# A change to a kernel

A Trainium2 kernel in Tile for eight cores. Each change is traced through the code before it is run; then its result is given, and at the end why.

## The inputs

From the reference program:

~~~python
D_MODEL = 1024
BATCH = 1
SEQ = 512
DEPTH = 1
POOL_WINDOWS = (2, 4, 8, 16)
POOL_GROUPS = len(POOL_WINDOWS)
POOL_WIDTH = D_MODEL
POOL_GROUP = POOL_WIDTH // POOL_GROUPS
SGU_CHUNK = 128
SGU_WIDTH = D_MODEL
SGU_HEADS = 8
SGU_HEAD_DIM = SGU_WIDTH // SGU_HEADS
N_BRANCHES = 2
IN_WIDTH = POOL_WIDTH + 2 * SGU_WIDTH + N_BRANCHES * D_MODEL
D_FF = 2816
CONV_WIDTH = 3
PLE_DIM = 256
EPS = 1e-6
kernel_name = "hybrid_pool_sgu_convffn_ple"
_drawn_inputs = setup_float32
def setup_float32(seed: int = 0) -> dict:
    key = jax.random.key(0)
    ks = jax.random.split(key, 24)
    f32 = jnp.float32
    L, D = DEPTH, D_MODEL
    def nrm(k, shape, scale):
        return jax.random.normal(k, shape, f32) * scale
    def gain(k, shape):
        return 1.0 + 0.05 * jax.random.normal(k, shape, f32)
    return {
        "x": nrm(ks[0], (BATCH, SEQ, D), 1.0),
        "p": nrm(ks[1], (DEPTH, BATCH, SEQ, PLE_DIM), 1.0),
        "mix_norm": gain(ks[2], (L, D)),
        "w_in": nrm(ks[3], (L, D, IN_WIDTH), D ** -0.5),
        "w_pool": nrm(ks[4], (L, POOL_GROUPS, POOL_GROUP, POOL_GROUP), POOL_GROUP ** -0.5),
        "pool_scale": gain(ks[5], (L, POOL_WIDTH)),
        "sgu_norm": gain(ks[6], (L, SGU_WIDTH)),
        "w_spatial": nrm(ks[7], (L, SGU_HEADS, SGU_CHUNK, SGU_CHUNK), 0.5 * SGU_CHUNK ** -0.5),
        "b_spatial": gain(ks[8], (L, SGU_HEADS, SGU_CHUNK)),
        "w_branch_a": nrm(ks[9], (L, POOL_WIDTH, D), POOL_WIDTH ** -0.5),
        "w_branch_b": nrm(ks[10], (L, SGU_WIDTH, D), SGU_WIDTH ** -0.5),
        "w_out": nrm(ks[11], (L, D, D), D ** -0.5),
        "ffn_norm": gain(ks[12], (L, D)),
        "w_up": nrm(ks[13], (L, D, 2 * D_FF), D ** -0.5),
        "conv_w": nrm(ks[14], (L, CONV_WIDTH, 2 * D_FF), CONV_WIDTH ** -0.5),
        "conv_b": nrm(ks[15], (L, 2 * D_FF), 0.02),
        "w_down": nrm(ks[16], (L, D_FF, D), D_FF ** -0.5),
        "ple_norm": gain(ks[17], (L, D)),
        "w_ple_gate": nrm(ks[18], (L, D, D), D ** -0.5),
        "w_ple": nrm(ks[19], (L, PLE_DIM, D), PLE_DIM ** -0.5),
        "final_norm": gain(ks[20], (D,)),
    }
def setup_float32(seed=0):
    import zlib
    import numpy as np
    out = dict(_drawn_inputs(seed))
    spreads = {}
    factors = {'sgu_norm': 22.593,
     'b_spatial': 3.796,
     'conv_b': 4.319,
     'ple_norm': 74.622,
     'pool_scale': 4.297,
     'ffn_norm': 3.277}
    for name, (base, spread) in spreads.items():
        noise = np.random.default_rng([zlib.crc32(name.encode()), seed]).standard_normal(out[name].shape)
        drawn = base * np.exp(spread * noise) if base else spread * noise
        out[name] = __import__('jax').numpy.asarray(drawn.astype(out[name].dtype))
    for name, factor in factors.items():
        out[name] = (out[name] * factor).astype(out[name].dtype)
    return out
def setup_inputs():
    return {k: jnp.asarray(v).astype(jnp.bfloat16) for k, v in setup_float32(0).items()}
~~~

## The kernel

This version passes the check below. Parts that the changes do not touch are left out, as marked.

~~~python
from contextlib import ExitStack
import numpy as np
import ml_dtypes
from concourse import mybir
import concourse.bass as bass
from concourse.libnrt import logical_to_physical_core_id, get_dma_mask_from_physical, PhysicalAddress
ALL = ("core_a", "core_b", "hbm")
def input_shard_spec():
    pair = ("core_a", "core_b")
    return {
        "x": (None, "hbm", None),
        "p": (None, None, ALL, None),
        "w_pool": (None, pair, None, None),
        "pool_scale": (None, pair),
        "sgu_norm": (None, pair),
        "w_spatial": (None, pair, None, None),
        "b_spatial": (None, pair, None),
        "w_branch_a": (None, None, "hbm"),
        "w_branch_b": (None, None, "hbm"),
        "w_out": (None, None, "hbm"),
        "w_down": (None, ALL, None),
    }
# ... lines 23 to 42 left out
def kernel(tc, ins, outs):
    nc = tc.nc
    bf = mybir.dt.bfloat16
    f32 = mybir.dt.float32
    i32 = mybir.dt.int32
    AF = mybir.ActivationFunctionType
    OP = mybir.AluOpType
    AX = mybir.AxisListType
    G = [list(range(8))]
    ds = bass.ds
    EPS = 1e-6
    tab_d = nc.inline_tensor(core_tables(), name="core_tab")
    id_d = nc.inline_tensor(np.eye(128, dtype=ml_dtypes.bfloat16), name="ident_tab")
    with tc.sbuf_pool(name="sb", bufs=1) as sb, tc.psum_pool(name="ps", bufs=8) as ps, ExitStack() as stack:
        def T(shape, dt, name, tag=None, bufs=None):
            return sb.tile(shape, dt, name=name, tag=tag or name, bufs=bufs)
        def P(shape, dt, name):
            return ps.tile(shape, dt, name=name, tag="bank")
# ... lines 61 to 68 left out
        drcv = [T([128, 8, 2, 64], bf, "drcv%d" % i) for i in range(4)]
        oall = T([64, 8, 1024], bf, "oall")
        received = [xh, xo, vall, rab, grc, *mp, *xall, s1all, *drcv, oall]
        cc = stack.enter_context(tc.collective(replica_groups=G, shared_outs=[t[:] for t in received], sems=len(received)))
        sems = list(cc.sems)
        stack.enter_context(tc.manual_schedule())
        def arms():
            for arm in tc.SwitchCoreId([mybir.EngineType.Pool], n=512):
                lg = arm.logical
                def send(out, in_, recv, to):
                    dst = logical_to_physical_core_id((lg - lg % 8 + to) % 128, arm.node_id_4, trn_type="TRN2")
                    mask = get_dma_mask_from_physical(arm.pa.phys, dst)
                    cc.remote_dma(out, in_, remote_sem=recv, pid=PhysicalAddress.from_phys(dst).pnc,
                                  routing_id=arm.pa.rid, dma_engine_mask=mask)
                    return bin(mask).count("1")
                yield lg % 8, send
        def to_partner(out, in_):
            recv = sems.pop()
            for me, send in arms():
                n = send(out, in_, recv, me ^ 1)
            return lambda: cc.wait_inc(recv, n, acquire=[out])
        def bcast(out, in_, **pattern):
            recv = sems.pop()
            inc = cc.remote_dma_broadcast_einops(out, in_, remote_sem=recv, **pattern)
            return lambda: cc.wait_inc(recv, inc, acquire=[out])
        def after(load, inst):
            tc.add_manual_dep(load.ins, inst.ins.name,
                              mybir.DependencyInfo(mybir.DependencyClass.Sync, mybir.DependencyReason.DATA),
                              reason="load order")
            return load
        xs = T([128, 2, 1024], bf, "xs")
        ident = T([128, 128], bf, "ident")
# ... lines 101 to 106 left out
        pid = nc.sync.partition_id()
# ... lines 108 to 110 left out
        wp = T([128, 8, 256], bf, "wp")
# ... lines 112 to 115 left out
        w_gate_v = ins["w_in"][0].rearrange("(k p) (s h c) -> p k s h c", p=128, s=5, h=2)
        tab = T([128, 296], bf, "tab")
        wpool = T([128, 2, 256], bf, "wpool")
        for w, off in ((wv, 2048), (wp, 0), (wu, 1024)):
            nc.sync.dma_start(out=w[:], in_=w_in_v[:, :, ds(off + tg * 256, 256)])
        nc.sync.dma_start(out=tab[:], in_=tab_d[ds(pid, 1), :, :].rearrange("a p c -> p (a c)"))
        nc.sync.dma_start(out=wpool[:], in_=ins["w_pool"][0, 0].rearrange("(i p) c -> p i c", p=128))
        ws = T([128, 2, 128], bf, "ws")
        nc.gpsimd.dma_start(out=ws[:], in_=ins["w_spatial"][0].rearrange("h t s -> t h s"))
# ... lines 125 to 129 left out
        nc.gpsimd.affine_select(out=tril[:], in_=tril[:], compare_op=OP.is_ge, fill=0.0, base=0,
                                pattern=[[1, 128]], channel_multiplier=-1)
        recv = sems.pop()
        for me, send in arms():
            g, a = me // 2, me % 2
            rows = xs[(g % 2) * 64:(g % 2) * 64 + 64, g // 2, :]
            n = send(xh[:], xs[112:128, 1, :], recv, me ^ 1)
            n += send(xo[a * 64:(a + 1) * 64, :], rows[:, (1 - a) * 512:(2 - a) * 512], recv, me ^ 1)
            n += send(xo[a * 64:(a + 1) * 64, :], rows[:, a * 512:(a + 1) * 512], recv, me)
        cc.wait_inc(recv, n, acquire=[xh[:], xo[:]])
        vrow = T([28, 128], bf, "vrow")
        for i, n in enumerate(("ffn_norm", "ple_norm", "final_norm")):
# ... lines 142 to 148 left out
        ones = T([128, 128], bf, "ones")
# ... lines 150 to 153 left out
        nc.vector.memset(epst[:], EPS)
        def warm(n, w=128):
            q = P([128, 128], f32, "warm")
            for _ in range(n):
                nc.tensor.matmul(q[:, 0:w], lhsT=ones[:], rhs=ones[:, 0:w], start=True, stop=True)
        def rsqrt_steps(out, x, tag):
            sh = list(x.shape)
            a = T(sh, f32, tag + "_a")
            b = T(sh, f32, tag + "_b")
            v = nc.vector
            yield v.tensor_scalar(a[:].bitcast(i32), x[:].bitcast(i32), 1, None, op0=OP.logical_shift_right)
            yield v.tensor_scalar(out[:].bitcast(i32), a[:].bitcast(i32), -1.0, float(0x5F3759DF), op0=OP.mult, op1=OP.add)
            for _ in range(2):
                yield v.tensor_tensor(b[:], out[:], out[:], op=OP.mult)
                yield v.scalar_tensor_tensor(b[:], b[:], -0.5, x[:], op0=OP.mult, op1=OP.mult)
                yield v.scalar_tensor_tensor(out[:], b[:], 1.5, out[:], op0=OP.add, op1=OP.mult)
        def rsqrt(out, x, tag):
            for _ in rsqrt_steps(out, x, tag):
                pass
        warm(22)
        xT = T([128, 8, 272], bf, "xT")
        junk = T([128, 1024], bf, "junk")
        junk2 = T([128, 1024], bf, "junk2")
        KD = 5
# ... lines 178 to 180 left out
        gmix = T([128, 8], f32, "gmix")
        for t in range(2):
            xp = P([128, 8, 128], bf, "xp")
            for k in range(8):
                nc.tensor.transpose(xp[:, k, :], xs[:, t, k * 128:(k + 1) * 128], ident[:])
            if t == 0:
                mps = P([128, 8], bf, "mps")
                nc.tensor.transpose(mps[:], mrow[:], ident[0:8, 0:8])
                nc.vector.tensor_copy(gmix[:], mps[:])
            nc.vector.tensor_tensor(xT[:, 0:KD, t * 128:(t + 1) * 128], xp[:, 0:KD, :],
# ... lines 191 to 194 left out
        nc.vector.tensor_scalar(ms[:], ss[:], 1.0 / 1024, EPS, op0=OP.mult, op1=OP.add)
        r = T([128, 2], f32, "r")
        rsqrt(r, ms, "r")
        identf = T([128, 128], f32, "identf")
        nc.vector.tensor_copy(identf[:], ident[:])
        def ztok(w, nm):
            q = P([128, 2, 256], f32, nm)
            for t in range(2):
                for k in range(8):
                    nc.tensor.matmul(q[:, t, :], lhsT=xT[:, k, t * 128:(t + 1) * 128], rhs=w[:, k, :],
                                     start=(k == 0), stop=(k == 7))
            return q
        vg = T([128, 2, 256], bf, "vg")
        vss = T([128, 2], f32, "vss")
        dg = T([128, 4, 128], f32, "dg")
        vq = ztok(wv, "vq")
        for t in range(2):
            nc.vector.tensor_scalar(dg[:, t, :], identf[:], r[:, t:t + 1], None, op0=OP.mult)
        for t in range(2):
            gel = nc.scalar.activation(vg[:, t, :], vq[:, t, :], AF.Gelu, scale=r[:, t:t + 1])
            nc.vector.scalar_tensor_tensor(junk2[:, 0:256], vg[:, t, :], 1.0, vg[:, t, :], op0=OP.mult, op1=OP.mult,
                                           accum_out=vss[:, t:t + 1])
        vsnd = T([128, 8, 2], f32, "vsnd")
# ... lines 218 to 227 left out
        w_bb = T([128, 8, 512], bf, "w_bb")
        def load_branch(n, w):
            v = ins[n][0].rearrange("(k p) c -> p k c", p=128)
            return [nc.sync.dma_start(out=w[:, h * 4:h * 4 + 4, :], in_=v[:, h * 4:h * 4 + 4, :]) for h in range(2)]
# ... lines 232 to 237 left out
        nc.scalar.activation(junk[0:16, :], xh[:], AF.Square, accum_out=ssh[:])
        def zc(w, nm, between=None):
            q = P([128, 2, 256], f32, nm)
            for j in range(2):
                for k in range(8):
                    nc.tensor.matmul(q[:, j, :], lhsT=w[:, k, j], rhs=xT[:, k, 0:256], start=(k == 0), stop=(k == 7))
                if j == 0 and between:
                    between()
            return q
        def scaled(q, nm):
            z = T([128, 2, 256], f32, nm + "_s", tag="zc", bufs=2)
            last = nc.vector.tensor_tensor(z[:], q[:], rb[:].unsqueeze(1).to_broadcast([128, 2, 256]), op=OP.mult)
            return z, last
        hp = P([128, 8, 16], bf, "hp")
        for k in range(8):
            nc.tensor.transpose(hp[:, k, :], xh[:, k * 128:(k + 1) * 128], ident[0:16, 0:16])
        uq = zc(wu[:].rearrange("p k (j c) -> p k j c", j=2), "uq")
        wsp = P([128, 2, 128], bf, "wsp")
        wsT = T([128, 2, 128], bf, "wsT")
        for j in range(2):
            nc.tensor.transpose(wsp[:, j, :], ws[:, j, :], ident[:])
        zq = ztok(wp, "zq")
        nc.vector.tensor_tensor(xT[:, :, 256:272], hp[:], gmix[:].unsqueeze(2).to_broadcast([128, 8, 16]), op=OP.mult)
        uz, _ = scaled(uq, "uz")
        u = T([128, 2, 256], bf, "u")
        nc.scalar.activation(u[:], uz[:], AF.Gelu)
        nc.vector.tensor_tensor(wsT[:], wsp[:], tril[:].unsqueeze(1).to_broadcast([128, 2, 128]), op=OP.mult)
        vsum = T([128, 2], f32, "vsum")
        msh = T([16, 1], f32, "msh")
        rv = T([128, 2], f32, "rv")
        rh = T([16, 1], f32, "rh")
        nc.vector.tensor_reduce(vsum[:], vall[:].rearrange("p r f -> p f r"), axis=AX.X, op=OP.add)
        nc.vector.tensor_scalar(msh[:], ssh[:], 1.0 / 1024, EPS, op0=OP.mult, op1=OP.add)
        nc.vector.tensor_scalar(vsum[:], vsum[:], 1.0 / 1024, EPS, op0=OP.mult, op1=OP.add)
        for _ in zip(rsqrt_steps(rv, vsum, "rv"), rsqrt_steps(rh, msh, "rh")):
            pass
        vn = T([128, 2, 256], bf, "vn")
        for t in range(2):
            nc.vector.tensor_scalar(vn[:, t, :], vg[:, t, :], rv[:, t:t + 1], None, op0=OP.mult)
        sab = T([128, 8, 4, 64], bf, "sab")
        sabv = sab[:].rearrange("p (g h) x i -> p h x g i", h=2)
        mx = P([128, 2, 256], f32, "mx")
        for j in range(2):
# ... lines 281 to 285 left out
        vcol = T([128, 28], f32, "vcol")
        nc.scalar.activation(vcol[:], vps[:], AF.Copy)
        gffn, gple, gfin = (vcol[:, i * 8:i * 8 + 8] for i in range(3))
        zhq = P([16, 256], f32, "zhq")
        for k in range(8):
            nc.tensor.matmul(zhq[:], lhsT=xT[:, k, 256:272], rhs=wp[:, k, :], start=(k == 0), stop=(k == 7))
        zpool = T([128, 2, 256], bf, "zpool")
        zh = T([16, 256], bf, "zh")
        for t in range(2):
            nc.vector.tensor_scalar(zpool[:, t, :], zq[:, t, :], r[:, t:t + 1], None, op0=OP.mult)
        mxs = T([128, 2, 256], f32, "mxs")
        for j in range(2):
            nc.vector.scalar_tensor_tensor(
                mxs[:, j, :].rearrange("p (n t) -> p n t", n=2), mx[:, j, :].rearrange("p (n t) -> p n t", n=2),
                vcol[:, 26 + j:27 + j], bsp[:, j, :].unsqueeze(1).to_broadcast([128, 2, 128]), op0=OP.mult, op1=OP.add)
        nc.vector.tensor_scalar(zh[:], zhq[:], rh[:, 0:1], None, op0=OP.mult)
        nc.vector.tensor_tensor(sabv[:, 0, 2:4], mxs[:].rearrange("p j (g i) -> p j g i", i=64),
                                u[:].rearrange("p j (g i) -> p j g i", i=64), op=OP.mult)
        pT = P([128, 2, 256], f32, "pT")
# ... lines 305 to 313 left out
        goutv = gout[:].rearrange("p (g h) k i -> p k h g i", h=2)
        aq = P([128, 2, 256], f32, "aq")
        def pool_mm():
            for j in range(2):
                for i in range(2):
                    nc.tensor.matmul(aq[:, j, :], lhsT=wpool[:, i, j * 128:(j + 1) * 128], rhs=pTs[:, i, :],
                                     start=(i == 0), stop=(i == 1))
        gaq = zc(wga, "gaq", pool_mm)
        aev = [nc.scalar.activation(sabv[:, 0, j], aq[:, j, :].rearrange("p (g i) -> p g i", i=64), AF.Copy,
                                    scale=vcol[:, 24 + j:25 + j]) for j in range(2)]
        nc.vector.tensor_copy(sabv[:, 1], sabv[:, 0])
        after(load_branch("w_branch_b", w_bb)[0], aev[0])
        bcast(rab[:], sab[:], rearrange="R p S x i -> S p R x i")()
        gaz, _ = scaled(gaq, "gaz")
        nc.scalar.activation(goutv[:, 0], gaz[:].rearrange("p h (g i) -> p h g i", i=64), AF.Tanh, scale=0.5)
        gbq = zc(wgb, "gbq")
        gbz, gb_done = scaled(gbq, "gbz")
        nc.scalar.activation(goutv[:, 1], gbz[:].rearrange("p h (g i) -> p h g i", i=64), AF.Tanh, scale=0.5)
        bcast(grc[:], gout[:], rearrange="R p S k i -> S p R k i")()
        w_o = T([128, 8, 512], bf, "w_o")
        for i, h in enumerate((th, 1 - th)):
# ... lines 335 to 343 left out
        rabv = rab[:].rearrange("p (q a) x i -> p q x a i", a=2)
        def branch(w, br, nm):
            q = P([128, 4, 128], f32, nm)
            for kh in range(2):
                for n in range(4):
                    for k in range(kh * 4, kh * 4 + 4):
                        nc.tensor.matmul(q[:, n, :], lhsT=w[:, k, n * 128:(n + 1) * 128],
                                         rhs=rabv[:, k // 2, br * 2 + k % 2], start=(kh == n == k == 0), stop=(n == 3 and k == 7))
            return q
        gk = grc[:].rearrange("p (q a) k i -> p q k a i", a=2)
        def v4(x):
            return x.rearrange("p q (a i) -> p q a i", a=2)
        ya = branch(w_ba, 0, "ya")
        yb = branch(w_bb, 1, "yb")
        ma = T([128, 4, 128], f32, "ma")
        nc.vector.scalar_tensor_tensor(v4(ma[:]), gk[:, :, 0], 1.0, v4(ya[:]), op0=OP.add, op1=OP.mult)
# ... lines 360 to 363 left out
            nc.vector.scalar_tensor_tensor(v4(mb[:, s, :]), gk[:, s, 1], 1.0, v4(yb[:, s, :]), op0=OP.add, op1=OP.mult)
            mo_done = nc.vector.tensor_tensor(mo[i][:], ma[:, s, :], mb[:, s, :], op=OP.add)
            to_partner(mp[i][:], mo[i][:])()
        w_up = T([128, 2, 2, 2, 2, 352], bf, "w_up")
        upv = ins["w_up"][0].rearrange("(h i j p) (s c) -> p i h j s c", p=128, h=2, i=2, s=2)
        def load_up(i, h, gate=None):
            for j in range(2):
                ld = nc.sync.dma_start(out=w_up[:, i, h, j], in_=upv[:, i, h, j, :, ds(pid * 352, 352)])
                if j == 0 and gate is not None:
                    after(ld, gate)
        load_up(0, 0, mo_done)
        load_up(0, 1)
        oq = [P([128, 2, 128], f32, "oq%d" % i) for i in range(2)]
        x1 = [T([128, 2, 128], bf, "x1_%d" % i) for i in range(2)]
        sq1 = T([128, 4, 128], bf, "sq1")
        def out_mm(i, ks):
            for k in ks:
                src = (mo if k < 4 else mp)[(k % 4) // 2]
                for n in range(2):
                    c = (i * 2 + n) * 128
                    nc.tensor.matmul(oq[i][:, n, :], lhsT=w_o[:, k, c:c + 128], rhs=src[:, k % 2, :],
                                     start=(k == n == 0), stop=(n == 1 and k == 7))
        for i in range(2):
            out_mm(i, range(4))
        for i in range(2):
            out_mm(i, range(4, 8))
            x1i = nc.vector.scalar_tensor_tensor(x1[i][:], oq[i][:], 0.5, xoT[:, 2 * i:2 * i + 2, :], op0=OP.mult, op1=OP.add)
            nc.scalar.activation(sq1[:, 2 * i:2 * i + 2, :], x1[i][:], AF.Square)
            bcast(xall[i][:], x1[i][:].rearrange("p j t -> p (j t)"), repeat="R p f -> S p R f")()
            load_up(1, i, x1i)
        st1 = P([128, 1], f32, "st1")
        for k in range(4):
            nc.tensor.matmul(st1[:], lhsT=sq1[:, k, :], rhs=ones[:, 0:1], start=(k == 0), stop=(k == 3))
        s1 = T([128, 1], f32, "s1")
        nc.vector.tensor_copy(s1[:], st1[:])
        bcast(s1all[:], s1[:], repeat="R p f -> S p R f")()
        crow = T([8, 352], bf, "crow")
        nc.sync.dma_start(out=crow[0:6, :], in_=ins["conv_w"][0].rearrange("k (h c) -> (k h) c", h=2)[:, ds(pid * 352, 352)])
        nc.sync.dma_start(out=crow[6:8, :], in_=ins["conv_b"][0].rearrange("(h c) -> h c", h=2)[:, ds(pid * 352, 352)])
        pm = T([64, 256], bf, "pm")
        nc.sync.dma_start(out=pm[:], in_=ins["p"][0, 0])
        w_dn = T([128, 3, 1024], bf, "w_dn")
        nc.sync.dma_start(out=w_dn[:, 0:2, :], in_=ins["w_down"][0, 0:256, :].rearrange("(k p) c -> p k c", p=128))
        nc.sync.dma_start(out=w_dn[0:96, 2, :], in_=ins["w_down"][0, 256:352, :])
        xres = T([128, 8, 64], bf, "xres")
# ... lines 409 to 415 left out
        w_g = T([128, 8, 1024], bf, "w_g")
        gv = ins["w_ple_gate"][0].rearrange("(k p) c -> p k c", p=128)
        for h in range(2):
            nc.sync.dma_start(out=w_g[:, :, h * 512:(h + 1) * 512], in_=gv[:, :, h * 512:(h + 1) * 512])
        for h in range(2):
            for j in range(2):
                k = h * 4 + j
                nc.vector.tensor_scalar(w_up[:, 0, h, j], w_up[:, 0, h, j], gffn[:, k:k + 1], None, op0=OP.mult)
        def up_mm(q, j, s, i):
            n = 128 if j < 2 else 96
            for h in range(2):
                for jj in range(2):
                    nc.tensor.matmul(q[0:n].rearrange("p (a g i) -> p a g i", a=2, g=4),
                                     lhsT=w_up[:, i, h, jj, s, j * 128:j * 128 + n],
                                     rhs=xall[i][:].rearrange("p (g h) (j a i) -> p h j a g i", h=2, j=2, a=2)[:, h, jj],
                                     start=(i == h == jj == 0), stop=(i == h == jj == 1))
        uq = {(j, s): P([128, 512], f32, "uq%d%d" % (j, s)) for j in range(2) for s in range(2)}
        warm(20)
        for j in range(2):
            for s in range(2):
                up_mm(uq[j, s], j, s, 0)
        ms1 = T([128, 4], f32, "ms1")
        sv = s1all[:].rearrange("p (g h) f -> p g (h f)", h=2)
        nc.vector.tensor_tensor(ms1[:], sv[:, :, 0], sv[:, :, 1], op=OP.add)
        nc.vector.tensor_scalar(ms1[:], ms1[:], 1.0 / 1024, EPS, op0=OP.mult, op1=OP.add)
        r1 = T([128, 4], f32, "r1")
        rsqrt(r1, ms1, "r1")
        for g in range(4):
            nc.vector.tensor_scalar(dg[:, g, :], identf[:], r1[:, g:g + 1], None, op0=OP.mult)
        r1q = P([128, 2, 4, 64], f32, "r1q")
        for g in range(4):
            nc.tensor.matmul(r1q[:, :, g, :], lhsT=onesf[:], rhs=dg[:, g, :], start=True, stop=True)
        r1b = T([128, 512], f32, "r1b")
        nc.scalar.activation(r1b[:], r1q[:].rearrange("p a g i -> p (a g i)"), AF.Copy)
        for h in range(2):
            for j in range(2):
                k = h * 4 + 2 + j
                if j == 0:
                    nc.scalar.activation(w_up[:, 1, h, j], w_up[:, 1, h, j], AF.Copy, scale=gffn[:, k:k + 1])
                else:
                    nc.vector.tensor_scalar(w_up[:, 1, h, j], w_up[:, 1, h, j], gffn[:, k:k + 1], None, op0=OP.mult)
        cps = P([128, 3, 8], bf, "cps")
        for j in range(3):
            n = 128 if j < 2 else 96
            nc.tensor.transpose(cps[0:n, j, :], crow[:, j * 128:j * 128 + n], ident[0:8, 0:8])
        cv = T([128, 3, 8], f32, "cv")
        nc.scalar.activation(cv[:, 0:2, :], cps[:, 0:2, :], AF.Copy)
        nc.scalar.activation(cv[0:96, 2, :], cps[0:96, 2, :], AF.Copy)
        fT = T([128, 3, 512], bf, "fT")
        tiles = [(j, s) for j in range(3) for s in range(2)]
        ups, cs, gs = {}, {}, {}
        def rows(i):
            return 128 if tiles[i][0] < 2 else 96
        def scale_up(i, q):
            n = rows(i)
            ups[i] = sb.tile([128, 512], f32, name="up", bufs=3)
            nc.vector.tensor_tensor(ups[i][0:n], q[0:n], r1b[0:n], op=OP.mult)
        def tap2(i):
            n, (j, s) = rows(i), tiles[i]
            cs[i] = sb.tile([128, 512], f32, name="c", bufs=3)
            nc.scalar.activation(cs[i][0:n], ups[i][0:n], AF.Identity, scale=cv[0:n, j, 4 + s:5 + s], bias=cv[0:n, j, 6 + s:7 + s])
        def taps(i):
            n, (j, s) = rows(i), tiles[i]
            for tap, d in ((2, 1), (0, 2)):
                nc.vector.scalar_tensor_tensor(cs[i][0:n, d:], ups[i][0:n, 0:512 - d], cv[0:n, j, tap + s:tap + s + 1],
                                               cs[i][0:n, d:], op0=OP.mult, op1=OP.add)
        upb = T([128, 2, 514], bf, "upb")
        nc.vector.memset(upb[:, :, 0:2], 0.0)
        dgc = T([96, 2, 3, 96], bf, "dgc")
        for s in range(2):
            for tap in range(3):
                nc.scalar.activation(dgc[:, s, tap, :], ident[0:96, 0:96], AF.Copy,
                                     scale=cv[0:96, 2, 2 * tap + s:2 * tap + s + 1])
        def diag_taps(s):
            q = P([128, 512], f32, "cq%d" % s)
            for tap in range(3):
                nc.tensor.matmul(q[0:96], lhsT=dgc[:, s, tap, :], rhs=upb[0:96, s, tap:tap + 512],
                                 start=(tap == 0), stop=(tap == 2))
            return q
        def gelu(i):
            gs[i] = sb.tile([128, 512], f32, name="g", bufs=2)
            nc.scalar.activation(gs[i][0:rows(i)], cs[i][0:rows(i)], AF.Gelu)
        def product(i, eng):
            n, j = rows(i), tiles[i][0]
            eng.tensor_tensor(fT[0:n, j, :], gs[i - 1][0:n], cs[i][0:n], op=OP.mult)
        for i in range(4):
            up_mm(uq[tiles[i]], *tiles[i], 1)
        for i in (4, 5):
            uq[tiles[i]] = P([128, 512], f32, "uq%d" % i)
# ... lines 505 to 520 left out
        gs[4] = sb.tile([128, 512], f32, name="g", bufs=2)
# ... lines 522 to 533 left out
        pl, gz, gt, x3 = (tail[:, i] for i in range(4))
        nc.scalar.activation(pl[:], plq[:], AF.Copy, scale=0.5)
        def bc(g, i=0, n=8):
            return g[:, i:i + n].unsqueeze(2).to_broadcast([128, n, 64])
        HV = (slice(0, 4), slice(4, 8))
        dsnds = T([128, 4, 8, 2, 64], bf, "dsnd", tag="w_ba")
        sq2 = T([128, 8, 64], bf, "sq2")
        h3 = T([128, 8, 64], bf, "h3")
        dq = {}
        def down(c, js):
            for j in js:
                n = 128 if j < 2 else 96
                nc.tensor.matmul(dq[c][:], lhsT=w_dn[0:n, j, c * 128:(c + 1) * 128], rhs=fT[0:n, j, :],
                                 start=(j == 0), stop=(j == 2))
        ND = 5
# ... lines 549 to 562 left out
            else:
                nc.scalar.activation(dsnds[:, c // 2, :, c % 2, :], src, AF.Copy)
        nc.scalar.preload_act_table(AF.Sqrt)
        x2 = [P([128, 4, 64], f32, "x2_%d" % i) for i in range(2)]
        gq = [P([128, 4, 64], f32, "gq%d" % i) for i in range(2)]
        st2 = P([128, 64], f32, "st2")
        warm(12)
        for i in range(4):
            c = slice(2 * i, 2 * i + 2)
            xi = x2[i // 2][:, (i % 2) * 2:(i % 2) * 2 + 2, :]
            nc.tensor.matmul(xi, lhsT=ident[:], rhs=xres[:, c, :], start=True, stop=False)
            for rr in range(8):
                nc.tensor.matmul(xi, lhsT=ident[:], rhs=drcv[i][:, rr], start=False, stop=(rr == 7))
            nc.vector.tensor_tensor(h3[:, c, :], xi, bc(gple, 2 * i, 2), op=OP.mult)
            nc.scalar.activation(sq2[:, c, :], xi, AF.Square)
            if i % 2:
                if i == 3:
                    for k in range(8):
                        nc.tensor.matmul(st2[:], lhsT=ones[:], rhs=sq2[:, k, :], start=(k == 0), stop=(k == 7))
                for n in range(8):
                    for k in range(2 * i - 2, 2 * i + 2):
                        nc.tensor.matmul(gq[n // 4][:, n % 4, :], lhsT=w_g[:, k, n * 128:(n + 1) * 128], rhs=h3[:, k, :],
                                         start=(n % 4 == k == 0), stop=(n % 4 == 3 and k == 7))
        sd2 = T([128, 64], f32, "sd2")
        nc.scalar.activation(sd2[:], st2[:], AF.Sqrt, scale=1.0 / 1024, bias=epst[:])
        nc.scalar.preload_act_table(AF.Tanh)
# ... lines 589 to 595 left out
        nc.scalar.preload_act_table(AF.Sqrt)
        for i in range(2):
            nc.vector.scalar_tensor_tensor(x3[:, HV[i], :], gt[:, HV[i], :], 1.0, pl[:, HV[i], :], op0=OP.add, op1=OP.mult)
            nc.vector.tensor_tensor(x3[:, HV[i], :], x3[:, HV[i], :], x2[i][:], op=OP.add)
            nc.scalar.activation(sq3[:, HV[i], :], x3[:, HV[i], :], AF.Square)
            nc.gpsimd.tensor_tensor(x3g[:, HV[i], :], x3[:, HV[i], :], bc(gfin, 4 * i, 4), op=OP.mult)
        st3 = P([64, 1], f32, "st3")
# ... lines 603 to 608 left out
        os_ = T([64, 1024], bf, "os_")
# ... lines 610 to 614 left out
            ops.append(q[:].rearrange("p k c -> p (k c)"))
        nc.vector.tensor_scalar(os_[:, 0:512], ops[0], rs3[:, 0:1], None, op0=OP.mult)
        nc.scalar.activation(os_[:, 512:1024], ops[1], AF.Copy, scale=rs3[:, 0:1])
        bcast(oall[:], os_[:], repeat="R p f -> S p R f")()
        nc.sync.dma_start(out=outs[0][0].rearrange("(r p) c -> p r c", p=64), in_=oall[:])
~~~

## The check

Each version is built for the chip and then run in the instruction-level simulator with its race detector on. The run must end, and the outputs must be finite and agree with the reference within bounds. A version can fail by a data race, a semaphore race, a deadlock, NaN or inf, wrong values, a read of memory that it has not written, or a refusal by the build. The simulator fills memory that was never written with NaN and refuses most reads of bytes that still belong to an earlier tile. Tile gives a tile its slot at its first write; tiles of one tag take their slots in the order in which the code first writes them, while other ready work may be reordered; a deadlock over slots is found when the kernel is built.

## Change 1, to the kernel above

~~~diff
--- before.py
+++ after.py
@@ -75,16 +75,19 @@
         def arms():
             for arm in tc.SwitchCoreId([mybir.EngineType.Pool], n=512):
                 lg = arm.logical
+                def phys(rank):
+                    return logical_to_physical_core_id((lg - lg % 8 + rank) % 128, arm.node_id_4, trn_type="TRN2")
                 def send(out, in_, recv, to):
-                    dst = logical_to_physical_core_id((lg - lg % 8 + to) % 128, arm.node_id_4, trn_type="TRN2")
+                    dst = phys(to)
                     mask = get_dma_mask_from_physical(arm.pa.phys, dst)
                     cc.remote_dma(out, in_, remote_sem=recv, pid=PhysicalAddress.from_phys(dst).pnc,
                                   routing_id=arm.pa.rid, dma_engine_mask=mask)
                     return bin(mask).count("1")
-                yield lg % 8, send
+                total = sum(bin(get_dma_mask_from_physical(phys(q), phys(0))).count("1") for q in range(8))
+                yield lg % 8, send, total
         def to_partner(out, in_):
             recv = sems.pop()
-            for me, send in arms():
+            for me, send, _ in arms():
                 n = send(out, in_, recv, me ^ 1)
             return lambda: cc.wait_inc(recv, n, acquire=[out])
         def bcast(out, in_, **pattern):
@@ -116,9 +119,13 @@
         w_gate_v = ins["w_in"][0].rearrange("(k p) (s h c) -> p k s h c", p=128, s=5, h=2)
         tab = T([128, 296], bf, "tab")
         wpool = T([128, 2, 256], bf, "wpool")
+        crow = T([8, 352], bf, "crow")
         for w, off in ((wv, 2048), (wp, 0), (wu, 1024)):
             nc.sync.dma_start(out=w[:], in_=w_in_v[:, :, ds(off + tg * 256, 256)])
-        nc.sync.dma_start(out=tab[:], in_=tab_d[ds(pid, 1), :, :].rearrange("a p c -> p (a c)"))
+            if off == 2048:
+                nc.sync.dma_start(out=tab[:], in_=tab_d[ds(pid, 1), :, :].rearrange("a p c -> p (a c)"))
+        nc.sync.dma_start(out=crow[0:6, :], in_=ins["conv_w"][0].rearrange("k (h c) -> (k h) c", h=2)[:, ds(pid * 352, 352)])
+        nc.sync.dma_start(out=crow[6:8, :], in_=ins["conv_b"][0].rearrange("(h c) -> h c", h=2)[:, ds(pid * 352, 352)])
         nc.sync.dma_start(out=wpool[:], in_=ins["w_pool"][0, 0].rearrange("(i p) c -> p i c", p=128))
         ws = T([128, 2, 128], bf, "ws")
         nc.gpsimd.dma_start(out=ws[:], in_=ins["w_spatial"][0].rearrange("h t s -> t h s"))
@@ -130,7 +137,7 @@
         nc.gpsimd.affine_select(out=tril[:], in_=tril[:], compare_op=OP.is_ge, fill=0.0, base=0,
                                 pattern=[[1, 128]], channel_multiplier=-1)
         recv = sems.pop()
-        for me, send in arms():
+        for me, send, _ in arms():
             g, a = me // 2, me % 2
             rows = xs[(g % 2) * 64:(g % 2) * 64 + 64, g // 2, :]
             n = send(xh[:], xs[112:128, 1, :], recv, me ^ 1)
@@ -184,6 +191,8 @@
             for k in range(8):
                 nc.tensor.transpose(xp[:, k, :], xs[:, t, k * 128:(k + 1) * 128], ident[:])
             if t == 0:
+                identf = T([128, 128], f32, "identf")
+                nc.vector.tensor_copy(identf[:], ident[:])
                 mps = P([128, 8], bf, "mps")
                 nc.tensor.transpose(mps[:], mrow[:], ident[0:8, 0:8])
                 nc.vector.tensor_copy(gmix[:], mps[:])
@@ -195,13 +204,11 @@
         nc.vector.tensor_scalar(ms[:], ss[:], 1.0 / 1024, EPS, op0=OP.mult, op1=OP.add)
         r = T([128, 2], f32, "r")
         rsqrt(r, ms, "r")
-        identf = T([128, 128], f32, "identf")
-        nc.vector.tensor_copy(identf[:], ident[:])
         def ztok(w, nm):
-            q = P([128, 2, 256], f32, nm)
+            q = [P([128, 256], f32, nm + str(t)) for t in range(2)]
             for t in range(2):
                 for k in range(8):
-                    nc.tensor.matmul(q[:, t, :], lhsT=xT[:, k, t * 128:(t + 1) * 128], rhs=w[:, k, :],
+                    nc.tensor.matmul(q[t][:], lhsT=xT[:, k, t * 128:(t + 1) * 128], rhs=w[:, k, :],
                                      start=(k == 0), stop=(k == 7))
             return q
         vg = T([128, 2, 256], bf, "vg")
@@ -211,7 +218,7 @@
         for t in range(2):
             nc.vector.tensor_scalar(dg[:, t, :], identf[:], r[:, t:t + 1], None, op0=OP.mult)
         for t in range(2):
-            gel = nc.scalar.activation(vg[:, t, :], vq[:, t, :], AF.Gelu, scale=r[:, t:t + 1])
+            gel = nc.scalar.activation(vg[:, t, :], vq[t][:], AF.Gelu, scale=r[:, t:t + 1])
             nc.vector.scalar_tensor_tensor(junk2[:, 0:256], vg[:, t, :], 1.0, vg[:, t, :], op0=OP.mult, op1=OP.mult,
                                            accum_out=vss[:, t:t + 1])
         vsnd = T([128, 8, 2], f32, "vsnd")
@@ -251,16 +258,18 @@
         hp = P([128, 8, 16], bf, "hp")
         for k in range(8):
             nc.tensor.transpose(hp[:, k, :], xh[:, k * 128:(k + 1) * 128], ident[0:16, 0:16])
+        nc.vector.tensor_tensor(xT[:, :, 256:272], hp[:], gmix[:].unsqueeze(2).to_broadcast([128, 8, 16]), op=OP.mult)
+        zq = ztok(wp, "zq")
         uq = zc(wu[:].rearrange("p k (j c) -> p k j c", j=2), "uq")
+        zhq = P([16, 256], f32, "zhq")
+        for k in range(8):
+            nc.tensor.matmul(zhq[:], lhsT=xT[:, k, 256:272], rhs=wp[:, k, :], start=(k == 0), stop=(k == 7))
         wsp = P([128, 2, 128], bf, "wsp")
         wsT = T([128, 2, 128], bf, "wsT")
         for j in range(2):
             nc.tensor.transpose(wsp[:, j, :], ws[:, j, :], ident[:])
-        zq = ztok(wp, "zq")
-        nc.vector.tensor_tensor(xT[:, :, 256:272], hp[:], gmix[:].unsqueeze(2).to_broadcast([128, 8, 16]), op=OP.mult)
-        uz, _ = scaled(uq, "uz")
+        zpool = T([128, 2, 256], bf, "zpool")
         u = T([128, 2, 256], bf, "u")
-        nc.scalar.activation(u[:], uz[:], AF.Gelu)
         nc.vector.tensor_tensor(wsT[:], wsp[:], tril[:].unsqueeze(1).to_broadcast([128, 2, 128]), op=OP.mult)
         vsum = T([128, 2], f32, "vsum")
         msh = T([16, 1], f32, "msh")
@@ -269,11 +278,14 @@
         nc.vector.tensor_reduce(vsum[:], vall[:].rearrange("p r f -> p f r"), axis=AX.X, op=OP.add)
         nc.vector.tensor_scalar(msh[:], ssh[:], 1.0 / 1024, EPS, op0=OP.mult, op1=OP.add)
         nc.vector.tensor_scalar(vsum[:], vsum[:], 1.0 / 1024, EPS, op0=OP.mult, op1=OP.add)
-        for _ in zip(rsqrt_steps(rv, vsum, "rv"), rsqrt_steps(rh, msh, "rh")):
-            pass
+        for i, _ in enumerate(zip(rsqrt_steps(rv, vsum, "rv"), rsqrt_steps(rh, msh, "rh"))):
+            if i in (1, 4):
+                nc.vector.tensor_scalar(zpool[:, i // 4, :], zq[i // 4][:], r[:, i // 4:i // 4 + 1], None, op0=OP.mult)
         vn = T([128, 2, 256], bf, "vn")
         for t in range(2):
             nc.vector.tensor_scalar(vn[:, t, :], vg[:, t, :], rv[:, t:t + 1], None, op0=OP.mult)
+        uz, _ = scaled(uq, "uz")
+        nc.scalar.activation(u[:], uz[:], AF.Gelu)
         sab = T([128, 8, 4, 64], bf, "sab")
         sabv = sab[:].rearrange("p (g h) x i -> p h x g i", h=2)
         mx = P([128, 2, 256], f32, "mx")
@@ -286,19 +298,13 @@
         vcol = T([128, 28], f32, "vcol")
         nc.scalar.activation(vcol[:], vps[:], AF.Copy)
         gffn, gple, gfin = (vcol[:, i * 8:i * 8 + 8] for i in range(3))
-        zhq = P([16, 256], f32, "zhq")
-        for k in range(8):
-            nc.tensor.matmul(zhq[:], lhsT=xT[:, k, 256:272], rhs=wp[:, k, :], start=(k == 0), stop=(k == 7))
-        zpool = T([128, 2, 256], bf, "zpool")
         zh = T([16, 256], bf, "zh")
-        for t in range(2):
-            nc.vector.tensor_scalar(zpool[:, t, :], zq[:, t, :], r[:, t:t + 1], None, op0=OP.mult)
+        nc.vector.tensor_scalar(zh[:], zhq[:], rh[:, 0:1], None, op0=OP.mult)
         mxs = T([128, 2, 256], f32, "mxs")
         for j in range(2):
             nc.vector.scalar_tensor_tensor(
                 mxs[:, j, :].rearrange("p (n t) -> p n t", n=2), mx[:, j, :].rearrange("p (n t) -> p n t", n=2),
                 vcol[:, 26 + j:27 + j], bsp[:, j, :].unsqueeze(1).to_broadcast([128, 2, 128]), op0=OP.mult, op1=OP.add)
-        nc.vector.tensor_scalar(zh[:], zhq[:], rh[:, 0:1], None, op0=OP.mult)
         nc.vector.tensor_tensor(sabv[:, 0, 2:4], mxs[:].rearrange("p j (g i) -> p j g i", i=64),
                                 u[:].rearrange("p j (g i) -> p j g i", i=64), op=OP.mult)
         pT = P([128, 2, 256], f32, "pT")
@@ -322,13 +328,13 @@
         aev = [nc.scalar.activation(sabv[:, 0, j], aq[:, j, :].rearrange("p (g i) -> p g i", i=64), AF.Copy,
                                     scale=vcol[:, 24 + j:25 + j]) for j in range(2)]
         nc.vector.tensor_copy(sabv[:, 1], sabv[:, 0])
-        after(load_branch("w_branch_b", w_bb)[0], aev[0])
+        after(load_branch("w_branch_b", w_bb)[0], aev[1])
         bcast(rab[:], sab[:], rearrange="R p S x i -> S p R x i")()
         gaz, _ = scaled(gaq, "gaz")
         nc.scalar.activation(goutv[:, 0], gaz[:].rearrange("p h (g i) -> p h g i", i=64), AF.Tanh, scale=0.5)
         gbq = zc(wgb, "gbq")
-        gbz, gb_done = scaled(gbq, "gbz")
-        nc.scalar.activation(goutv[:, 1], gbz[:].rearrange("p h (g i) -> p h g i", i=64), AF.Tanh, scale=0.5)
+        gbz, _ = scaled(gbq, "gbz")
+        gb_done = nc.scalar.activation(goutv[:, 1], gbz[:].rearrange("p h (g i) -> p h g i", i=64), AF.Tanh, scale=0.5)
         bcast(grc[:], gout[:], rearrange="R p S k i -> S p R k i")()
         w_o = T([128, 8, 512], bf, "w_o")
         for i, h in enumerate((th, 1 - th)):
@@ -350,9 +356,36 @@
                         nc.tensor.matmul(q[:, n, :], lhsT=w[:, k, n * 128:(n + 1) * 128],
                                          rhs=rabv[:, k // 2, br * 2 + k % 2], start=(kh == n == k == 0), stop=(n == 3 and k == 7))
             return q
+        cps = P([128, 3, 8], bf, "cps")
+        for j in range(3):
+            n = 128 if j < 2 else 96
+            nc.tensor.transpose(cps[0:n, j, :], crow[:, j * 128:j * 128 + n], ident[0:8, 0:8])
+        cv = T([128, 3, 8], f32, "cv")
+        nc.scalar.activation(cv[:, 0:2, :], cps[:, 0:2, :], AF.Copy)
+        nc.scalar.activation(cv[0:96, 2, :], cps[0:96, 2, :], AF.Copy)
+        dgc = T([96, 2, 3, 96], bf, "dgc")
+        for s in range(2):
+            for tap in range(3):
+                nc.scalar.activation(dgc[:, s, tap, :], ident[0:96, 0:96], AF.Copy,
+                                     scale=cv[0:96, 2, 2 * tap + s:2 * tap + s + 1])
         gk = grc[:].rearrange("p (q a) k i -> p q k a i", a=2)
         def v4(x):
             return x.rearrange("p q (a i) -> p q a i", a=2)
+        w_up = T([128, 2, 2, 2, 2, 352], bf, "w_up")
+        upv = ins["w_up"][0].rearrange("(h i j p) (s c) -> p i h j s c", p=128, h=2, i=2, s=2)
+        def load_up(i, h, gate=None):
+            for j in range(2):
+                ld = nc.sync.dma_start(out=w_up[:, i, h, j], in_=upv[:, i, h, j, :, ds(pid * 352, 352)])
+                if j == 0 and gate is not None:
+                    after(ld, gate)
+        def fold_norm(i, h, j, eng):
+            k = h * 4 + i * 2 + j
+            if eng is nc.scalar:
+                eng.activation(w_up[:, i, h, j], w_up[:, i, h, j], AF.Copy, scale=gffn[:, k:k + 1])
+            else:
+                eng.tensor_scalar(w_up[:, i, h, j], w_up[:, i, h, j], gffn[:, k:k + 1], None, op0=OP.mult)
+        load_up(0, 0)
+        load_up(0, 1)
         ya = branch(w_ba, 0, "ya")
         yb = branch(w_bb, 1, "yb")
         ma = T([128, 4, 128], f32, "ma")
@@ -364,15 +397,7 @@
             nc.vector.scalar_tensor_tensor(v4(mb[:, s, :]), gk[:, s, 1], 1.0, v4(yb[:, s, :]), op0=OP.add, op1=OP.mult)
             mo_done = nc.vector.tensor_tensor(mo[i][:], ma[:, s, :], mb[:, s, :], op=OP.add)
             to_partner(mp[i][:], mo[i][:])()
-        w_up = T([128, 2, 2, 2, 2, 352], bf, "w_up")
-        upv = ins["w_up"][0].rearrange("(h i j p) (s c) -> p i h j s c", p=128, h=2, i=2, s=2)
-        def load_up(i, h, gate=None):
-            for j in range(2):
-                ld = nc.sync.dma_start(out=w_up[:, i, h, j], in_=upv[:, i, h, j, :, ds(pid * 352, 352)])
-                if j == 0 and gate is not None:
-                    after(ld, gate)
-        load_up(0, 0, mo_done)
-        load_up(0, 1)
+        load_up(1, 0, mo_done)
         oq = [P([128, 2, 128], f32, "oq%d" % i) for i in range(2)]
         x1 = [T([128, 2, 128], bf, "x1_%d" % i) for i in range(2)]
         sq1 = T([128, 4, 128], bf, "sq1")
@@ -385,21 +410,22 @@
                                      start=(k == n == 0), stop=(n == 1 and k == 7))
         for i in range(2):
             out_mm(i, range(4))
+        for h in range(2):
+            for j in range(2):
+                fold_norm(0, h, j, nc.scalar)
         for i in range(2):
             out_mm(i, range(4, 8))
             x1i = nc.vector.scalar_tensor_tensor(x1[i][:], oq[i][:], 0.5, xoT[:, 2 * i:2 * i + 2, :], op0=OP.mult, op1=OP.add)
             nc.scalar.activation(sq1[:, 2 * i:2 * i + 2, :], x1[i][:], AF.Square)
             bcast(xall[i][:], x1[i][:].rearrange("p j t -> p (j t)"), repeat="R p f -> S p R f")()
-            load_up(1, i, x1i)
+            if i:
+                load_up(1, 1, x1i)
         st1 = P([128, 1], f32, "st1")
         for k in range(4):
             nc.tensor.matmul(st1[:], lhsT=sq1[:, k, :], rhs=ones[:, 0:1], start=(k == 0), stop=(k == 3))
         s1 = T([128, 1], f32, "s1")
-        nc.vector.tensor_copy(s1[:], st1[:])
+        nc.vector.tensor_scalar(s1[:], st1[:], 1.0 / 1024, EPS / 2, op0=OP.mult, op1=OP.add)
         bcast(s1all[:], s1[:], repeat="R p f -> S p R f")()
-        crow = T([8, 352], bf, "crow")
-        nc.sync.dma_start(out=crow[0:6, :], in_=ins["conv_w"][0].rearrange("k (h c) -> (k h) c", h=2)[:, ds(pid * 352, 352)])
-        nc.sync.dma_start(out=crow[6:8, :], in_=ins["conv_b"][0].rearrange("(h c) -> h c", h=2)[:, ds(pid * 352, 352)])
         pm = T([64, 256], bf, "pm")
         nc.sync.dma_start(out=pm[:], in_=ins["p"][0, 0])
         w_dn = T([128, 3, 1024], bf, "w_dn")
@@ -418,9 +444,8 @@
         for h in range(2):
             nc.sync.dma_start(out=w_g[:, :, h * 512:(h + 1) * 512], in_=gv[:, :, h * 512:(h + 1) * 512])
         for h in range(2):
-            for j in range(2):
-                k = h * 4 + j
-                nc.vector.tensor_scalar(w_up[:, 0, h, j], w_up[:, 0, h, j], gffn[:, k:k + 1], None, op0=OP.mult)
+            fold_norm(1, h, 0, nc.scalar)
+            fold_norm(1, h, 1, nc.vector)
         def up_mm(q, j, s, i):
             n = 128 if j < 2 else 96
             for h in range(2):
@@ -431,36 +456,24 @@
                                      start=(i == h == jj == 0), stop=(i == h == jj == 1))
         uq = {(j, s): P([128, 512], f32, "uq%d%d" % (j, s)) for j in range(2) for s in range(2)}
         warm(20)
-        for j in range(2):
-            for s in range(2):
-                up_mm(uq[j, s], j, s, 0)
+        for s in range(2):
+            up_mm(uq[0, s], 0, s, 0)
+        for s in range(2):
+            up_mm(uq[0, s], 0, s, 1)
+        for s in range(2):
+            up_mm(uq[1, s], 1, s, 0)
         ms1 = T([128, 4], f32, "ms1")
         sv = s1all[:].rearrange("p (g h) f -> p g (h f)", h=2)
         nc.vector.tensor_tensor(ms1[:], sv[:, :, 0], sv[:, :, 1], op=OP.add)
-        nc.vector.tensor_scalar(ms1[:], ms1[:], 1.0 / 1024, EPS, op0=OP.mult, op1=OP.add)
         r1 = T([128, 4], f32, "r1")
         rsqrt(r1, ms1, "r1")
-        for g in range(4):
-            nc.vector.tensor_scalar(dg[:, g, :], identf[:], r1[:, g:g + 1], None, op0=OP.mult)
+        nc.vector.tensor_tensor(dg[:], identf[:].unsqueeze(1).to_broadcast([128, 4, 128]),
+                                r1[:].unsqueeze(2).to_broadcast([128, 4, 128]), op=OP.mult)
         r1q = P([128, 2, 4, 64], f32, "r1q")
         for g in range(4):
             nc.tensor.matmul(r1q[:, :, g, :], lhsT=onesf[:], rhs=dg[:, g, :], start=True, stop=True)
         r1b = T([128, 512], f32, "r1b")
         nc.scalar.activation(r1b[:], r1q[:].rearrange("p a g i -> p (a g i)"), AF.Copy)
-        for h in range(2):
-            for j in range(2):
-                k = h * 4 + 2 + j
-                if j == 0:
-                    nc.scalar.activation(w_up[:, 1, h, j], w_up[:, 1, h, j], AF.Copy, scale=gffn[:, k:k + 1])
-                else:
-                    nc.vector.tensor_scalar(w_up[:, 1, h, j], w_up[:, 1, h, j], gffn[:, k:k + 1], None, op0=OP.mult)
-        cps = P([128, 3, 8], bf, "cps")
-        for j in range(3):
-            n = 128 if j < 2 else 96
-            nc.tensor.transpose(cps[0:n, j, :], crow[:, j * 128:j * 128 + n], ident[0:8, 0:8])
-        cv = T([128, 3, 8], f32, "cv")
-        nc.scalar.activation(cv[:, 0:2, :], cps[:, 0:2, :], AF.Copy)
-        nc.scalar.activation(cv[0:96, 2, :], cps[0:96, 2, :], AF.Copy)
         fT = T([128, 3, 512], bf, "fT")
         tiles = [(j, s) for j in range(3) for s in range(2)]
         ups, cs, gs = {}, {}, {}
@@ -481,11 +494,6 @@
                                                cs[i][0:n, d:], op0=OP.mult, op1=OP.add)
         upb = T([128, 2, 514], bf, "upb")
         nc.vector.memset(upb[:, :, 0:2], 0.0)
-        dgc = T([96, 2, 3, 96], bf, "dgc")
-        for s in range(2):
-            for tap in range(3):
-                nc.scalar.activation(dgc[:, s, tap, :], ident[0:96, 0:96], AF.Copy,
-                                     scale=cv[0:96, 2, 2 * tap + s:2 * tap + s + 1])
         def diag_taps(s):
             q = P([128, 512], f32, "cq%d" % s)
             for tap in range(3):
@@ -498,7 +506,7 @@
         def product(i, eng):
             n, j = rows(i), tiles[i][0]
             eng.tensor_tensor(fT[0:n, j, :], gs[i - 1][0:n], cs[i][0:n], op=OP.mult)
-        for i in range(4):
+        for i in (2, 3):
             up_mm(uq[tiles[i]], *tiles[i], 1)
         for i in (4, 5):
             uq[tiles[i]] = P([128, 512], f32, "uq%d" % i)
@@ -563,26 +571,27 @@
             else:
                 nc.scalar.activation(dsnds[:, c // 2, :, c % 2, :], src, AF.Copy)
         nc.scalar.preload_act_table(AF.Sqrt)
-        x2 = [P([128, 4, 64], f32, "x2_%d" % i) for i in range(2)]
+        x2 = [P([128, 2, 64], f32, "x2_%d" % i) for i in range(4)]
         gq = [P([128, 4, 64], f32, "gq%d" % i) for i in range(2)]
         st2 = P([128, 64], f32, "st2")
-        warm(12)
+        def gate_mm(ks):
+            for n in range(8):
+                for k in ks:
+                    nc.tensor.matmul(gq[n // 4][:, n % 4, :], lhsT=w_g[:, k, n * 128:(n + 1) * 128], rhs=h3[:, k, :],
+                                     start=(n % 4 == k == 0), stop=(n % 4 == 3 and k == 7))
         for i in range(4):
             c = slice(2 * i, 2 * i + 2)
-            xi = x2[i // 2][:, (i % 2) * 2:(i % 2) * 2 + 2, :]
-            nc.tensor.matmul(xi, lhsT=ident[:], rhs=xres[:, c, :], start=True, stop=False)
+            nc.tensor.matmul(x2[i][:], lhsT=ident[:], rhs=xres[:, c, :], start=True, stop=False)
             for rr in range(8):
-                nc.tensor.matmul(xi, lhsT=ident[:], rhs=drcv[i][:, rr], start=False, stop=(rr == 7))
-            nc.vector.tensor_tensor(h3[:, c, :], xi, bc(gple, 2 * i, 2), op=OP.mult)
-            nc.scalar.activation(sq2[:, c, :], xi, AF.Square)
-            if i % 2:
-                if i == 3:
-                    for k in range(8):
-                        nc.tensor.matmul(st2[:], lhsT=ones[:], rhs=sq2[:, k, :], start=(k == 0), stop=(k == 7))
-                for n in range(8):
-                    for k in range(2 * i - 2, 2 * i + 2):
-                        nc.tensor.matmul(gq[n // 4][:, n % 4, :], lhsT=w_g[:, k, n * 128:(n + 1) * 128], rhs=h3[:, k, :],
-                                         start=(n % 4 == k == 0), stop=(n % 4 == 3 and k == 7))
+                nc.tensor.matmul(x2[i][:], lhsT=ident[:], rhs=drcv[i][:, rr], start=False, stop=(rr == 7))
+            nc.vector.tensor_tensor(h3[:, c, :], x2[i][:], bc(gple, 2 * i, 2), op=OP.mult)
+            nc.scalar.activation(sq2[:, c, :], x2[i][:], AF.Square)
+            if i == 2:
+                gate_mm(range(2))
+        gate_mm(range(2, 6))
+        gate_mm((6, 7))
+        for k in range(8):
+            nc.tensor.matmul(st2[:], lhsT=ones[:], rhs=sq2[:, k, :], start=(k == 0), stop=(k == 7))
         sd2 = T([128, 64], f32, "sd2")
         nc.scalar.activation(sd2[:], st2[:], AF.Sqrt, scale=1.0 / 1024, bias=epst[:])
         nc.scalar.preload_act_table(AF.Tanh)
@@ -596,7 +605,9 @@
         nc.scalar.preload_act_table(AF.Sqrt)
         for i in range(2):
             nc.vector.scalar_tensor_tensor(x3[:, HV[i], :], gt[:, HV[i], :], 1.0, pl[:, HV[i], :], op0=OP.add, op1=OP.mult)
-            nc.vector.tensor_tensor(x3[:, HV[i], :], x3[:, HV[i], :], x2[i][:], op=OP.add)
+            for c in (2 * i, 2 * i + 1):
+                cs_ = slice(2 * c, 2 * c + 2)
+                nc.vector.tensor_tensor(x3[:, cs_, :], x3[:, cs_, :], x2[c][:], op=OP.add)
             nc.scalar.activation(sq3[:, HV[i], :], x3[:, HV[i], :], AF.Square)
             nc.gpsimd.tensor_tensor(x3g[:, HV[i], :], x3[:, HV[i], :], bc(gfin, 4 * i, 4), op=OP.mult)
         st3 = P([64, 1], f32, "st3")
@@ -615,5 +626,10 @@
             ops.append(q[:].rearrange("p k c -> p (k c)"))
         nc.vector.tensor_scalar(os_[:, 0:512], ops[0], rs3[:, 0:1], None, op0=OP.mult)
         nc.scalar.activation(os_[:, 512:1024], ops[1], AF.Copy, scale=rs3[:, 0:1])
-        bcast(oall[:], os_[:], repeat="R p f -> S p R f")()
-        nc.sync.dma_start(out=outs[0][0].rearrange("(r p) c -> p r c", p=64), in_=oall[:])
+        recv = sems.pop()
+        for me, send, total in arms():
+            send(oall[:, me, :], os_[:], recv, 0)
+            if me == 0:
+                cc.wait_inc(recv, total, acquire=[oall[:]])
+        with tc.If(pid == 0):
+            nc.sync.dma_start(out=outs[0][0].rearrange("(r p) c -> p r c", p=64), in_=oall[:])
~~~

### Trace

1. The hunks, in order.
- `arms()`: adds `phys(rank)`, yields a third value `total`; `to_partner` and the xh/xo loop unpack three.
- Loads: `tab` moves after `wv`; `crow` moves early (same [8,352] tile).
- `identf`: written under `t == 0`.
- `ztok`: two PSUM tiles instead of one, for `vq` and `zq`; readers become `vq[t][:]`, `zq[t][:]`.
- Pool/SGU part: the hp multiply, `zq`, `uq`, `zhq`, `wsp` are reordered; `zpool` moves into the rsqrt zip; `uz` and `u` follow `vn`.
- Gates: `aev[1]` for w_bb, `gb_done` becomes the tanh.
- `cps`, `cv`, `dgc`, the `w_up` tile and its first loads move before `branch`; `fold_norm` replaces the gain loops.
- `s1` takes the mean and EPS/2; `dg` becomes one broadcast multiply; `up_mm` order changes.
- `x2`: four banks instead of two; `warm(12)` goes; `gate_mm` splits k into 0-1, 2-5, 6-7.
- Output: the broadcast becomes a send to rank 0, with the wait in rank 0's arm and the store under `tc.If(pid == 0)`.

2. `arms()`. Does each unpacking match? The printed users are `to_partner`, the xh/xo loop and the last loop; all take three. For base `lg - lg % 8`, `phys(to)` is the old expression. `lg` is bound before the yield, and the generator is suspended while `send` runs, so the closure sees its own arm.

3. Loads. `crow[0:6]` gets conv_w's six rows and `crow[6:8]` conv_b's two, as before. The `cps` transpose reads all eight partitions after both. `cps[0:n, j, :]` has n = 128, 128, 96; `cv` reads only 0:96 of the third and `dgc` uses 0:96. Nothing unwritten is read. SBUF tiles keep their shapes, so growth is small.

4. `identf` is written from `ident`, already used by the transposes above it. First reader is `dg[:, t, :]`, later on VectorE. The name and bytes match.

5. `ztok`. Each tile is [128,256] f32, 1 KiB, one bank. With t=0, k=0 starts bank 0 and k=7 stops it; t=1 does the same in another. The Gelu may read `vq[0]` while TensorE fills `vq[1]`: separate banks, so no conflict. Legal.

6. Does the slot ring jam in the pool/SGU part? The first writes are hp, zq0, zq1, uq, zhq, wsp, mx, then those of the left-out lines 281-285 (a `vps` is read next). hp is freed by the multiply now directly after it; wsp by `wsT`; zq0 and zq1 inside the rsqrt loop; uq by `uz`, before mx's writes in the code. Even with all of zq0, zq1, uq, zhq, wsp, mx and vps held, that is seven of eight. A reader of an old tile can need a newer one to be written first, as the `mxs` lines read mx and also `vcol`, which is copied from vps, but both are among these seven. The unseen lines cannot be counted, but every reader shown comes early.

7. Zip loop. `rsqrt_steps` yields 2 + 2*3 = 8 times. i=1 gives index 0, i=4 gives index 1, i=7 nothing. Both halves of `zpool` are written, with `r` computed long before. The interleaved instructions touch neither `rv_*` nor `rh_*`. `zh` reads `zhq` and `rh` after the loop. The hp multiply writes columns 256:272 of xT; `zq` and `uq` read 0:256; `zhq` reads 256:272 after it.

8. Gates. Does a load wait on something behind it? `aev[1]` depends on `aq`, `vcol` and wpool, whose DMA is far ahead on SP. The tanh depends on `gbz`, before the load. load_up(0,·) is now ungated by `mo_done` and writes `w_up`, a tile with its own tag and no earlier owner. The w_bb and w_o loads ahead on SP do not depend on w_up. No cycle.

9. `fold_norm`. k = h*4 + i*2 + j: i=0 gives 0,1,4,5; i=1 gives 2,3,6,7, the old values. All four (0,·,·) folds go to ScalarE before `up_mm(...,0)`; (1,h,0) goes to ScalarE and (1,h,1) to VectorE. load_up(1,0) and load_up(1,1) both precede. Operands are SBUF with a [128,1] scale, legal. Each slab is folded once.

10. Statistics. Pair sum: (a/1024 + EPS/2) + (b/1024 + EPS/2) = (a+b)/1024 + EPS. The same value. `dg` as [128,4,128]: identf is broadcast over g and r1 over columns, equal to the four old writes.

11. `up_mm`. uq[0,s] gets i=0 (start) then i=1 (stop); uq[1,s] gets i=0, and `for i in (2, 3)` gives tiles (1,0) and (1,1) with i=1. Every bank has one start and one stop. Live tiles uq ×4, r1q, uq4, uq5 make seven; the warm tile has no reader.

12. Tail. First writes: x2_0, x2_1, x2_2, gq0, gq1, x2_3, st2: seven. x2 is held until x3, but `st2` is freed by `sd2`, and gq by the gate, whose lines are left out. The dq tiles ahead are drained by copies to dsnds, independent of x2. Is gq accumulated correctly? In gate_mm(range(2)), n=0,k=0 starts bank gq0, clearing its bits; n=1..3 overwrite their own columns; n=4 does this for gq1. Calls 2-5 and 6-7 add, and the stop falls on n%4==3,k==7. The Trainium skill's PSUM page gives this idiom: first_mm only on the first matmul issued in the bank, disjoint columns. h3 columns 0-1, then 2-5, 6-7 exist by then. Each x2 tile has its own start. x3 adds x2[c] over 2c:2c+2, covering 0:8.

13. Output. Each core sends os_ [64,1024] to `oall[:, me, :]` on rank 0; eight disjoint slabs fill it. Rank 0 waits for `total`, the summed mask popcounts of q=0..7 to 0. Each send's mask is from its own physical id to `phys(0)`, so arrivals equal `total` if `phys(q)` is core q's `arm.pa.phys`. A lower wait would be satisfied early; a full total means all landed. The DMA page's warning about shared semaphores is met by waiting for the full sum.

14. Is the store ordered after the wait? `acquire=[oall[:]]` on Pool stands in the rank-0 arm, and the SP store reads `oall`; Tile supplies that dependency. On ranks 1-7 no wait runs, and the store is skipped, so their unwritten oall is not read. Does a core without a wait hang? Nothing there waits on recv. Do two increments meet one wait? recv is a freshly popped semaphore, one use.

15. Remaining doubt: ranks 1-7 no longer write `outs[0]`. If the check compares each core's output, they hold NaN. No printed line says which cores are compared; rank 0 holds the whole result. Whether a wait inside one arm is accepted by the builder is also not stated.

16. Forecast: no printed line breaks. The riskiest new access is rank 0's SP read of `oall`, closed by `cc.wait_inc(recv, total, acquire=[oall[:]])`. What remains open is unwritten outputs on the other ranks, then acceptance of the conditional wait. A pass is the likelier result.

Verdict before the run: it passes the check (chance of passing: 71 in 100).

### Result

The version passed the check.

## Why change 1 passed

A near version read memory that it had not written, or went out of bounds:

~~~text
concourse.bass_interp.WorkerFailure: Worker process crashed during simulation: 1 (exit code 1), 2 (exit code 1), 3 (exit code 1), 4 (exit code 1), 7 (exit code 1), 8 (exit code 1)
Worker 1 raised RuntimeError: Attempt to read data for sbuf tensor xT_1727 (id: 41) accessed memory that's uninitialized
(The other workers' errors are in this exception's `raised`, and on stderr.)
~~~

From that version to this one:

~~~diff
--- before.py
+++ after.py
@@ -259,4 +259,5 @@
         for k in range(8):
             nc.tensor.transpose(hp[:, k, :], xh[:, k * 128:(k + 1) * 128], ident[0:16, 0:16])
+        nc.vector.tensor_tensor(xT[:, :, 256:272], hp[:], gmix[:].unsqueeze(2).to_broadcast([128, 8, 16]), op=OP.mult)
         zq = ztok(wp, "zq")
         uq = zc(wu[:].rearrange("p k (j c) -> p k j c", j=2), "uq")
@@ -268,5 +269,4 @@
         for j in range(2):
             nc.tensor.transpose(wsp[:, j, :], ws[:, j, :], ident[:])
-        nc.vector.tensor_tensor(xT[:, :, 256:272], hp[:], gmix[:].unsqueeze(2).to_broadcast([128, 8, 16]), op=OP.mult)
         zpool = T([128, 2, 256], bf, "zpool")
         u = T([128, 2, 256], bf, "u")
@@ -632,3 +632,4 @@
             if me == 0:
                 cc.wait_inc(recv, total, acquire=[oall[:]])
-        nc.sync.dma_start(out=outs[0][0].rearrange("(r p) c -> p r c", p=64), in_=oall[:])
+        with tc.If(pid == 0):
+            nc.sync.dma_start(out=outs[0][0].rearrange("(r p) c -> p r c", p=64), in_=oall[:])
~~~

The version could most easily have broken where `zhq` moved up. Its matmul reads `lhsT=xT[:, k, 256:272]`, and the only printed writer of those sixteen columns is `nc.vector.tensor_tensor(xT[:, :, 256:272], hp[:], ...)`. Here that multiply stands directly after the `hp` transposes, ahead of `zq`, `uq` and `zhq`, so the matmul is traced after its writer and waits for it.

In the near version the multiply stood after the `wsp` transposes, behind the `zhq` matmuls. Tile takes dependencies from the order in which the code accesses a tile, so the read had no earlier writer. The message fits: `xT_1727` "accessed memory that's uninitialized". It names the tensor, not the instruction, but the code gives the reader: the only change to `xT` between the two versions is the multiply's place, and of the reads between the two places only `zhq` takes 256:272.

The second risk is the output. Only core 0's arm declares `total` with `acquire=[oall[:]]`. A store after the join waits for the largest arm count, but on the other seven cores no peer sends to `oall`. The near version stored on all of them; `with tc.If(pid == 0):` removes that. What its store would have done there is not shown: the printed error is the xT read, which comes earlier.

On a chip. No chip run of this version is shown, and a pass in the simulator leaves that open.

The trace in hindsight. The forecast was right, and step 7 decided it: "`zhq` reads 256:272 after it".

Step 14 is false in the contrast it draws with "On ranks 1-7 no wait runs", and in "Nothing there waits on recv". `cc.wait_inc` here executes nothing in any arm, rank 0's included; it makes later accesses of `oall` wait, and at the join the other arms are padded up to the largest count. Every announced count is also waited for at the end of the kernel, and on ranks 1-7 that padding, not arrivals, is what meets it. The store's `tc.If` is what keeps ranks 1-7 from reading `oall`. Step 14's "Tile supplies that dependency" holds.

Step 6 leaned on unseen lines 281-285, step 12 on the unseen gate.

The result settles step 15's two doubts for this check: unwritten outputs on seven cores and an arm-only wait were both accepted. Step 13's count held as far as the run shows: it ended, so the arrivals on rank 0 reached `total`.

To carry over. When matmuls move earlier, find for each column range they read the instruction that writes it and check that the writer precedes them in the code. When a broadcast becomes a send to one core, check that only that core reads the buffer.
